# A change to a kernel

A Trainium2 kernel in raw Bass. Each change is traced through the code before it is run; then its result is given, and at the end why.

## The inputs

From the reference program:

~~~python
D_MODEL = 2048
BATCH = 1
SEQ = 256
DEPTH = 2
CHUNK = 64
Q_BLOCK = 128
SB_HEADS = 8
SB_HEAD_DIM = 128
SB_WIDTH = SB_HEADS * SB_HEAD_DIM
MLA_HEADS = 8
MLA_NOPE = 128
MLA_ROPE = 64
MLA_V = 128
MLA_Q_LORA = 768
MLA_KV_LORA = 512
ROPE_THETA = 10000.0
D_FF = 5632
CONV_WIDTH = 3
EPS = 1e-6
IN_SPLITS = [SB_WIDTH, SB_WIDTH, SB_WIDTH, MLA_Q_LORA, MLA_KV_LORA, MLA_ROPE, D_MODEL, D_MODEL]
IN_COLS = int(sum(IN_SPLITS))
kernel_name = "hybrid_stickbreak_mla_convffn"
_drawn_inputs = setup_inputs
def setup_inputs(seed: int = 0) -> dict:
    key = jax.random.key(seed)
    ks = jax.random.split(key, 20)
    f32 = jnp.float32
    def w(k, shape, fan_in):
        return jax.random.normal(k, shape, f32) * (fan_in ** -0.5)
    def gain(k, shape):
        return 1.0 + 0.02 * jax.random.normal(k, shape, f32)
    return {
        "x": jax.random.normal(ks[0], (BATCH, SEQ, D_MODEL), f32),
        "norm1_g": gain(ks[1], (DEPTH, D_MODEL)),
        "w_in": w(ks[2], (DEPTH, D_MODEL, IN_COLS), D_MODEL),
        "b_gate": 0.02 * jax.random.normal(ks[3], (DEPTH, 2 * D_MODEL), f32),
        "q_norm_g": gain(ks[4], (DEPTH, MLA_Q_LORA)),
        "w_uq": w(ks[5], (DEPTH, MLA_Q_LORA, MLA_HEADS * (MLA_NOPE + MLA_ROPE)), MLA_Q_LORA),
        "kv_norm_g": gain(ks[6], (DEPTH, MLA_KV_LORA)),
        "w_ukv": w(ks[7], (DEPTH, MLA_KV_LORA, MLA_HEADS * (MLA_NOPE + MLA_V)), MLA_KV_LORA),
        "w_proj_sb": w(ks[8], (DEPTH, SB_WIDTH, D_MODEL), SB_WIDTH),
        "w_proj_mla": w(ks[9], (DEPTH, MLA_HEADS * MLA_V, D_MODEL), MLA_HEADS * MLA_V),
        "w_out": w(ks[10], (DEPTH, D_MODEL, D_MODEL), D_MODEL),
        "norm2_g": gain(ks[11], (DEPTH, D_MODEL)),
        "w_up": w(ks[12], (DEPTH, D_MODEL, 2 * D_FF), D_MODEL),
        "conv_w": w(ks[13], (DEPTH, CONV_WIDTH, 2 * D_FF), CONV_WIDTH),
        "conv_b": 0.02 * jax.random.normal(ks[14], (DEPTH, 2 * D_FF), f32),
        "w_down": w(ks[15], (DEPTH, D_FF, D_MODEL), D_FF),
        "final_g": gain(ks[16], (D_MODEL,)),
    }
def setup_inputs(seed=0):
    import zlib
    import numpy as np
    out = dict(_drawn_inputs(seed))
    spreads = {}
    factors = {'norm1_g': 4.087,
     'b_gate': 8.0,
     'q_norm_g': 8.0,
     'kv_norm_g': 8.0,
     'norm2_g': 2.808,
     'conv_b': 2.821,
     'final_g': 2.899}
    for name, (base, spread) in spreads.items():
        noise = np.random.default_rng([zlib.crc32(name.encode()), seed]).standard_normal(out[name].shape)
        drawn = base * np.exp(spread * noise) if base else spread * noise
        out[name] = __import__('jax').numpy.asarray(drawn.astype(out[name].dtype))
    for name, factor in factors.items():
        out[name] = (out[name] * factor).astype(out[name].dtype)
    return out
~~~

## The kernel

This version passes the check below. Parts that the changes do not touch are left out, as marked.

~~~python
from contextlib import ExitStack, contextmanager
import numpy as np
import concourse.bass as bass
from concourse import mybir
F32 = mybir.dt.float32
F32R = mybir.dt.float32r
ALU = mybir.AluOpType
ACT = mybir.ActivationFunctionType
AX = mybir.AxisListType
P = 128
L = 2
D = 2048
S = 256
DT = D // P
HEADS = 8
ROPE = 64
CQ, CKV = 768, 512
CQT, CKVT = CQ // P, CKV // P
FF = 5632
EPS = 1e-6
SB_SCALE = float(P) ** -0.5
MLA_SCALE = float(P + ROPE) ** -0.5
MASKED = -1e38
PARTS = (4, 4, 3)
RAW = 4
HIS = 4
AHEAD = 3
BANKS = 4
HALVES = 480
TILES = 272
CHUNKS = L * HALVES // 2
FIRST_HALVES = ((0, 1), (2,), (), ())
HALF_CREDIT = 8
TILE_CREDIT = 4
ACT_CREDIT = 4
ONE_UP = 1
N1, N2, CG, BG, CONV = 0, 16, 32, 42, 74
PCOLS = CONV + 32 * sum(PARTS)
COS, SIN, KEEP, SBNEG, MNEG, TRI, NEG, ONE, EYE = 0, 256, 512, 896, 1280, 1664, 1792, 1920, 2048
CCOLS = 2176
class Count:
    def __init__(self):
        self.const, self.terms = 0, []
    def at(self, k=0, div=1, mul=1, plus=0):
        v = ((self.const + k) // div) * mul + plus
        for reg, per in self.terms:
            assert per % div == 0
            v = reg * (per // div * mul) + v
        return v
    def up(self, n=1):
        self.const += n
@contextmanager
def loop(eng, trips, *counts):
    with eng.Fori(0, trips) as i:
        began = [c.const for c, _ in counts]
        for c, per in counts:
            c.terms.append((i, per))
        yield i
        for (c, per), b in zip(counts, began):
            assert c.const - b == per, (c.const - b, per)
            c.terms.pop()
            c.const = b + trips * per
def blocked(nk, nm, kb=4):
    return [(m, k) for b in range(0, nk, kb) for m in range(nm) for k in range(b, b + kb)]
def trunk(nc, x_in, stream, params, consts, y_out):
    ctx = ExitStack()
    with ctx:
        top = [16384]
        def at(name, shape, dt, offset):
            return nc.alloc_sbuf_tensor_at(name, shape, dt, offset=offset)
        def new(name, shape, dt=F32):
            o = top[0]
            size = 4 * int(np.prod(shape[1:]))
            top[0] = o + (size + 31) // 32 * 32
            return at(name, shape, dt, o), o
        x, _ = new("x", [P, DT, S])
        h, _ = new("h", [P, DT, 2 * S], F32R)
        raw, o = new("raw", [P, RAW, 16, P])
        lo = at("lo", [P, RAW, 16, P], F32R, o)
        hi, _ = new("hi", [P, HIS, 8, P], F32R)
# ... lines 81 to 94 left out
        qr, _ = new("qr", [P, HEADS // 2, S])
        kr, _ = new("kr", [P, S])
        mv, r5 = new("mv", [P, 2, 1024])
        psb = at("psb", [P, 4, S], F32, r5)
        pmla = at("pmla", [P, 4, S], F32, r5 + 4 * 4 * S)
        k_st, _ = new("k_st", [P, S])
        v_st, _ = new("v_st", [P, 2, P])
        qn_st, o = new("qn_st", [P, S])
        swap = at("swap", [P, S], F32, o)
        qr_st, _ = new("qr_st", [P, S])
        mv_st, _ = new("mv_st", [P, 2, P])
        tmp, _ = new("tmp", [P, 2, S])
        sp, o = new("sp", [P, 384])
        rstd_kv = at("rstd_kv", [P, S + 2], F32, o)
        wgt, o = new("wgt", [P, 384])
        sqsum = at("sqsum", [P, S], F32, o)
        prob, o = new("prob", [P, 384])
        probT, _ = new("probT", [P, 384])
        sq = at("sq", [P, 2, S], F32, o)
        rstd, _ = new("rstd", [P, S + 2])
        rstd_q, _ = new("rstd_q", [P, 2])
        cst, _ = new("cst", [P, CCOLS])
        par, _ = new("par", [P, L * PCOLS + DT])
        norms, _ = new("norms", [P, BG])
        bias8, _ = new("bias8", [P, 8])
        gain4, _ = new("gain4", [P, 4])
        taps_g, _ = new("taps_g", [P, 16])
        taps_v, _ = new("taps_v", [P, 16])
        stat, _ = new("stat", [P, 8])
        assert top[0] <= 229344, top[0]
        def c_(a, n=P):
            return cst[:, a:a + n]
        def bank(name):
            return ctx.enter_context(nc.psum_tensor(name, [P, 512], F32))
        res = [bank(f"res{b}") for b in range(BANKS)]
        p_sb, p_ml, p_tr, p_st = bank("p_sb"), bank("p_ml"), bank("p_tr"), bank("p_st")
        def sem(name):
            return ctx.enter_context(nc.semaphore(name))
        landed = [sem(f"landed{s}") for s in range(RAW)]
        hi_done = sem("hi_done")
        split_done = sem("split_done")
        halves_used = sem("halves_used")
        tiles_done = sem("tiles_done")
        tmp_ready = sem("tmp_ready")
        tiles_free = sem("tiles_free")
        gain1_in, par_in, cst_in, y_out_sem = sem("gain1_in"), sem("par_in"), sem("cst_in"), sem("y_out_sem")
        x_landed = [sem(f"x_landed{q}") for q in range(4)]
        x_done = sem("x_done")
        y_gained, y_done = sem("y_gained"), sem("y_done")
        dve_step, act_step, pool_step = sem("dve_step"), sem("act_step"), sem("pool_step")
        sq_ready = sem("sq_ready")
        sq_added = sem("sq_added")
# ... lines 147 to 152 left out
        c_hi, c_ready = sem("c_hi"), sem("c_ready")
        gain_in = sem("gain_in")
        rope_done = sem("rope_done")
        bias_in = sem("bias_in")
        taps_in = sem("taps_in")
        k_staged, staged = sem("k_staged"), sem("staged")
        z_done, ln_done, sp_ready, p_done = sem("z_done"), sem("ln_done"), sem("sp_ready"), sem("p_done")
        logw_ready, w_ready, osb_done = sem("logw_ready"), sem("w_ready"), sem("osb_done")
        osb_hi, osb_free = sem("osb_hi"), sem("osb_free")
        s_done, max_ready, exp_done, prob_ready = sem("s_done"), sem("max_ready"), sem("exp_done"), sem("prob_ready")
        tr_done, tr_copied, om_done = sem("tr_done"), sem("tr_copied"), sem("om_done")
        om_hi, om_free = sem("om_hi"), sem("om_free")
        sig_done, psb_gated, mix_f32, mix_hi, mix_ready = (
# ... lines 166 to 168 left out
        SCALED = 16 + 11 + HEADS + 2 * DT + 2 * (FF // P)
        SUMS = 4
        SQUARES = CKVT + CQT + 2 * DT
        block = ctx.enter_context(nc.Block())
        @block.sync
        def _(sp_):
            sp_.dma_start(par[:, 0:DT], params[:, 0:DT]).then_inc(gain1_in, 16)
            for s in range(RAW):
                for q in ((0,), (1,), (2, 3), ())[s]:
                    sp_.dma_start(x[:, 4 * q:4 * q + 4, :], x_in[:, 4 * q:4 * q + 4, :]).then_inc(x_landed[q], 16)
                sp_.dma_start(raw[:, s, :, :], stream[s]).then_inc(landed[s], 16)
            sp_.dma_start(cst[:, :], consts).then_inc(cst_in, 16)
            sp_.dma_start(par[:, DT:], params[:, DT:]).then_inc(par_in, 16)
            with sp_.Fori(0, CHUNKS // RAW - 1) as i:
                for s in range(RAW):
                    sp_.wait_ge(halves_used, i * (2 * RAW) + (2 * s + 3 + HALF_CREDIT))
                    sp_.dma_start(raw[:, s, :, :], stream[i * RAW + (RAW + s)]).then_inc(landed[s], 16)
            for s in range(2):
                sp_.wait_ge(halves_used, 2 * (CHUNKS + s) - 2 * RAW + 3 + HALF_CREDIT)
                sp_.dma_start(raw[:, s, :, :], stream[CHUNKS + s]).then_inc(landed[s], 16)
            for q, ready, number in ((0, x_done, 1), (3, y_done, 1), (1, x_done, 2), (2, x_done, 3)):
                sp_.wait_ge(ready, number)
                sp_.dma_start(y_out[:, 4 * q:4 * q + 4, :], x[:, 4 * q:4 * q + 4, :]).then_inc(y_out_sem, 16)
            sp_.wait_ge(y_out_sem, 64)
            for s in range(RAW):
                sp_.wait_ge(landed[s], 16 * (CHUNKS // RAW + (s < 2)))
        @block.tensor
        def _(pe):
            U, T, HD = Count(), Count(), Count()
            pe.sem_inc(halves_used, HALF_CREDIT)
            for started in (z_done, om_done, sum_done):
                pe.sem_inc(started, ONE_UP)
            def half_ready():
                pe.wait_ge(split_done, U.at(1))
            def w_tile(idx):
                u = U.const
                return hi[:, u % HIS, idx, :], lo[:, u // 2 % RAW, 8 * (u % 2) + idx, :]
            def gemm(seq, nk, moving, ready=None, last_tile_inc=1, last_half_inc=1):
                for s, (m, k) in enumerate(seq):
# ... lines 208 to 219 left out
                    if idx == 7 or end:
                        a.then_inc(halves_used, last_half_inc if end else 1)
                        U.up(last_half_inc if end else 1)
                    if k == nk - 1:
                        b.then_inc(tiles_done, last_tile_inc if end else 1)
            def gemm_tokens(nk, acts, ready=None):
                for kp in range(nk // 2):
# ... lines 227 to 248 left out
                T.up(2)
            def norm_sum(number, squares, tokens=False, features=True):
                pe.wait_ge(sq_added, squares)
                pe.wait_ge(rstd_ready, number + ONE_UP)
                if tokens:
                    for b in range(2):
                        done = pe.matmul(p_st[:, S + b:S + b + 1], sqsum[:, b * P:b * P + P], c_(ONE, 1),
                                         start=(b == 0), stop=True, skip_group_check=True)
                if features:
                    done = pe.matmul(p_st[:, 0:S], c_(ONE), sqsum[:, :], start=not tokens, stop=True,
                                     skip_group_check=True)
                done.then_inc(sum_done, 1)
            def H(k):
                return h[:, k, :]
            def C(k):
                return chl[:, k, :]
            def B(k):
                return blend[:, k, :]
            def attention_scores(i, e):
# ... lines 268 to 271 left out
                pe.matmul(p_sb[:, S:384], k_st[:, P:S], q[:, P:S], start=False, stop=True,
                          skip_group_check=True).then_inc(z_done, 1)
                pe.wait_ge(staged, HD.at(1))
                pe.wait_ge(om_free, HD.at() + ONE_UP)
# ... lines 276 to 278 left out
                pe.matmul(p_ml[:, 0:P], qr_st[r, 0:P], kr[r, 0:P], start=False, stop=True, skip_group_check=True)
                pe.matmul(p_ml[:, P:384], qn_st[:, P:S], kn, start=False, stop=False, skip_group_check=True)
                pe.matmul(p_ml[:, P:384], qr_st[r, P:S], kr[r, :], start=False, stop=True,
                          skip_group_check=True).then_inc(s_done, 1)
            def attention_weights():
                pe.wait_ge(sp_ready, HD.at(1))
                pe.matmul(p_sb[:, 0:S], c_(TRI), sp[:, 0:S], start=False, stop=True, skip_group_check=True)
                pe.matmul(p_sb[:, P:S], c_(NEG), sp[:, S:384], start=False, stop=True, skip_group_check=True)
                pe.matmul(p_sb[:, S:384], c_(TRI), sp[:, S:384], start=False, stop=True,
                          skip_group_check=True).then_inc(p_done, 1)
                pe.wait_ge(prob_ready, HD.at(1))
                for b in range(3):
                    t = pe.transpose(p_tr[:, b * P:b * P + P], prob[:, b * P:b * P + P], c_(EYE))
                t.then_inc(tr_done, 1)
            def attention_values():
                pe.wait_ge(w_ready, HD.at(1))
                pe.matmul(p_sb[:, 0:S], v_st[:, 0, :], wgt[:, 0:S], start=True, stop=True, skip_group_check=True)
                pe.matmul(p_sb[:, P:S], v_st[:, 1, :], wgt[:, S:384], start=False, stop=True,
                          skip_group_check=True).then_inc(osb_done, 1)
                pe.wait_ge(tr_copied, HD.at(1))
                pe.matmul(p_ml[:, 0:S], mv_st[:, 0, :], probT[:, 0:S], start=True, stop=True, skip_group_check=True)
                pe.matmul(p_ml[:, P:S], mv_st[:, 1, :], probT[:, S:384], start=False, stop=True,
                          skip_group_check=True).then_inc(om_done, 1)
                HD.up()
            four = blocked(16, 4)
            with loop(pe, L, (U, HALVES), (T, TILES), (HD, HEADS)) as l:
                def first_h(k):
                    pe.wait_ge(h_ready, l * (2 * DT) + (k + 4))
                def second_h(k):
                    pe.wait_ge(h_ready, l * (2 * DT) + (DT + k + 4))
# ... lines 309 to 352 left out
                with loop(pe, 4, (U, 8), (T, 4)):
                    gemm(four, 16, B, lambda k: pe.wait_ge(mix_ready, l * DT + (k + 4)))
                    T.up(4)
                done = 0
# ... lines 357 to 370 left out
                    def ffn_in(k, done=done):
                        pe.wait_ge(ffn_ready, l * (FF // P) + (done + k + 4 + ACT_CREDIT))
# ... lines 373 to 382 left out
            norm_sum(L * SUMS, L * SQUARES + DT)
        @block.scalar
        def _(act):
            U, T, HD, N, G, FT, FG, FP, SQ, W, X = (Count() for _ in range(11))
            def split(k=AHEAD):
                u = U.const + k
                if u % 2 == 0:
                    act.wait_ge(landed[u // 2 % RAW], U.at(k, 8, 16, 16))
                act.wait_ge(halves_used, U.at(k + 1 - HIS + HALF_CREDIT))
                act.activation(hi[:, u % HIS, :, :], raw[:, u // 2 % RAW, 8 * (u % 2):8 * (u % 2) + 8, :],
                               ACT.Copy).then_inc(hi_done, 1)
            def halves(n):
                for _ in range(n):
                    split()
                    U.up()
            def take(last=1):
                act.wait_ge(tiles_done, T.at(1))
                act.wait_ge(tiles_free, T.at(3))
                act.activation(tmp[:, T.const % 2, :], res[T.const % BANKS][:, S:2 * S], ACT.Copy).then_inc(tmp_ready, last)
                T.up(last)
            def root(n, dst, src, factor=1.0):
                act.wait_ge(sum_done, N.at(1) + ONE_UP)
                act.activation(dst, src, ACT.Sqrt, scale=1.0 / (n * factor ** 2), bias=EPS / factor ** 2).then_inc(root_ready, 1)
                N.up()
            def square(src):
                act.wait_ge(sq_added, SQ.at(-1))
                act.activation(sq[:, SQ.const % 2, :], src, ACT.Square).then_inc(sq_ready, 1)
                SQ.up()
            def flat(t):
                return t.rearrange("p a t -> p (a t)")
            STEP = Count()
# ... lines 414 to 417 left out
            for q in range(4):
                act.wait_ge(x_landed[q], 16)
                for k in range(4 * q, 4 * q + 4):
                    act.activation(h[:, k, 0:S], x[:, k, :], ACT.Copy, scale=par[:, N1 + k:N1 + k + 1]).then_inc(h_hi, 1)
                for k in FIRST_HALVES[q]:
                    split(k)
            with loop(act, L, (U, HALVES), (T, TILES), (HD, HEADS), (N, SUMS), (G, DT), (FT, 2 * FF // P),
                      (FG, FF // P), (FP, FF // P), (SQ, SQUARES), (STEP, ACT_STEPS), (W, SCALED), (X, 2 * DT)) as l:
                def four_tiles(after_split=None):
                    for pair in range(2):
                        split()
                        if after_split and pair == 0:
                            after_split()
                        take()
                        take()
                        U.up()
                halves(4)
                act.activation(stat[:, 6:7], par[:, 0:1], ACT.Sqrt)
                halves(2)
                act.wait_ge(scaled, W.at() + ONE_UP)
                four_tiles(lambda: root(D, rstd[:, :], p_st[:, 0:S + 2]))
                W.up(4)
                with loop(act, 3, (U, 8), (T, 4), (W, 4)):
                    halves(6)
                    four_tiles()
                    W.up(4)
                def token_tiles(dst, cg, n, factor):
                    halves(n)
                    for blk in range(2):
                        act.wait_ge(tiles_done, T.at(1))
                        act.activation(dst[:, blk, 512 * cg:512 * cg + S], res[T.const % BANKS][:, 0:S], ACT.Copy,
                                       scale=factor[:, blk:blk + 1]).then_inc(tmp_ready, 1)
                        T.up()
                act.wait_ge(h_ready, X.at(DT))
                act.wait_ge(par_in, 16)
                act.activation(norms[:, N2:BG], par[:, bass.ds(l * PCOLS + N2, BG - N2)], ACT.Copy).then_inc(gain_in, 1)
                act.wait_ge(rstd_ready, N.at() + ONE_UP)
                for cg in range(2):
                    token_tiles(v, cg, 8, rstd[:, S:S + 2])
                def c_tiles(first, n):
                    for k in range(first, first + n):
                        W.up()
                        act.wait_ge(scaled, W.at() + ONE_UP)
                        square(craw[:, k, :])
                        act.wait_ge(gain_in, l * 2 + 1)
                        hi_of = act.activation(chl[:, k, 0:S], craw[:, k, :], ACT.Copy, scale=norms[:, CG + k:CG + k + 1])
                    hi_of.then_inc(c_hi, 1)
# ... lines 465 to 512 left out
                with loop(act, HEADS // 2, (U, 16), (T, 8), (HD, 2), (STEP, 4), (W, 8)) as i:
                    for e in range(2):
                        split()
                        U.up()
                        act.wait_ge(z_done, HD.at() + ONE_UP)
                        act.activation(k_st[:, :], flat(sbqk[:, bass.ds(i * 4 + 2 * e + 1, 1), :]), ACT.Copy,
                                       scale=SB_SCALE).then_inc(k_staged, 1)
# ... lines 520 to 523 left out
                        act.wait_ge(scaled, W.at() + ONE_UP)
                        act.wait_ge(z_done, HD.at(1) + ONE_UP)
                        act.activation(sp[:, :], p_sb[:, 0:384], ACT.Abs).then_inc(act_step, 1)
                        act.wait_ge(act_step, STEP.at(1))
                        act.activation(sp[:, :], sp[:, :], ACT.Exp, scale=-1.0).then_inc(act_step, 1)
                        act.wait_ge(act_step, STEP.at(2))
                        STEP.up(2)
                        act.activation(sp[:, :], sp[:, :], ACT.Ln, bias=1.0).then_inc(ln_done, 1)
                        split()
                        U.up()
                        act.wait_ge(max_ready, HD.at(1))
                        act.activation(prob[:, 0:P], prob[:, 0:P], ACT.Exp, bias=stat[:, 2:3], accum_out=stat[:, 4:5])
                        act.activation(prob[:, P:384], prob[:, P:384], ACT.Exp, bias=stat[:, 3:4],
                                       accum_out=stat[:, 5:6]).then_inc(exp_done, 1)
                        halves(2)
                        split()
                        act.wait_ge(logw_ready, HD.at(1))
                        act.activation(wgt[:, :], wgt[:, :], ACT.Exp).then_inc(w_ready, 1)
                        act.wait_ge(tr_done, HD.at(1))
                        act.activation(probT[:, :], p_tr[:, 0:384], ACT.Copy).then_inc(tr_copied, 1)
                        take()
                        take()
# ... lines 546 to 550 left out
                        act.wait_ge(osb_done, HD.at(1))
                        act.activation(flat(osb[:, bass.ds(i * 2 + e, 1), 0:S]), p_sb[:, 0:S], ACT.Copy).then_inc(osb_hi, 1)
                        act.wait_ge(om_done, HD.at(1) + ONE_UP)
                        act.activation(flat(omla[:, bass.ds(i * 2 + e, 1), 0:S]), p_ml[:, 0:S], ACT.Copy).then_inc(om_hi, 1)
                        HD.up()
                        W.up(4)
                def mixed(i, n):
                    for m in range(n, n + 2):
                        act.wait_ge(mix_f32, G.at(1))
                        act.activation(flat(blend[:, bass.ds(i * 4 + m, 1), 0:S]), pmla[:, m, :],
                                       ACT.Copy).then_inc(mix_hi, 1)
                        G.up()
                def sigmoids(i, n):
                    for m in range(n, n + 2):
                        for w in range(2):
                            sg = act.activation(sig[:, m, w * S:w * S + S], flat(gates[:, bass.ds(i * 8 + 2 * m + w, 1), :]),
                                                ACT.Sigmoid, bias=bias8[:, 2 * m + w:2 * m + w + 1])
                        sg.then_inc(sig_done, 1)
                def project(i, before):
# ... lines 570 to 573 left out
                    halves(1)
                    act.activation(bias8[:, :], par[:, bass.ds(l * PCOLS + i * 8 + BG, 8)], ACT.Copy).then_inc(act_step, 1)
                    STEP.up()
                    four_tiles()
# ... lines 578 to 597 left out
                def residual_tiles(i, next_norm, nhalves=6, gain=None, earlier=()):
                    def post(n):
                        for m in range(n, n + 2) if next_norm else ():
                            k = i * 4 + m
                            act.wait_ge(tiles_free, T.at(TILE_CREDIT - 1 + m - n))
                            square(flat(x[:, bass.ds(k, 1), :]))
                            g = gain4[:, m:m + 1] if gain is None else norms[:, gain + k:gain + k + 1]
                            act.activation(flat(h[:, bass.ds(k, 1), 0:S]), flat(x[:, bass.ds(k, 1), :]), ACT.Copy,
                                           scale=g).then_inc(h_hi, 1)
                            X.up()
                    for half in range(nhalves):
                        split()
                        if half < len(earlier):
                            earlier[half]()
                        U.up()
                    if next_norm and gain is None:
                        act.wait_ge(h_ready, X.at(DT))
                        act.activation(gain4[:, :], norms[:, bass.ds(i * 4 + N2, 4)], ACT.Copy).then_inc(act_step, 1)
                        STEP.up()
                    split()
                    take()
                    take()
                    U.up()
                    split()
                    if next_norm and gain is None:
                        act.wait_ge(act_step, STEP.at())
                    post(0)
                    take()
                    take()
                    U.up()
                    post(2)
# ... lines 629 to 633 left out
                def load_taps(dst, i, value, first):
                    act.wait_ge(conv_done, FT.at() + ONE_UP)
                    act.activation(dst[:, :], par[:, bass.ds(l * PCOLS + i * 32 + (CONV + 32 * first + 16 * value), 16)],
                                   ACT.Copy).then_inc(taps_in, 1)
                def tap2(m, dst, taps):
                    W.up()
                    act.wait_ge(scaled, W.at() + ONE_UP)
                    act.activation(dst[:, m, :], uconv[:, m, 2:2 + S], ACT.Identity, scale=taps[:, 4 * m + 2:4 * m + 3],
                                   bias=taps[:, 4 * m + 3:4 * m + 4]).then_inc(tap2_done, 1)
                    FT.up()
                def silu(m):
                    act.wait_ge(conv_done, FT.at(m - 3) + ONE_UP)
                    act.activation(fgate[:, m, :], fgate[:, m, :], ACT.Silu).then_inc(silu_done, 1)
                    FG.up()
                def product_hi(i, m):
                    act.wait_ge(ffn_f32, FP.at(1))
                    act.activation(flat(blend[:, bass.ds(i * 4 + m, 1), 0:S]), fgate[:, m, :], ACT.Copy).then_inc(ffn_hi, 1)
                    FP.up()
                def gate_group(i, first, part_start):
# ... lines 653 to 679 left out
                    U.up()
                def value_group(i, first, last=False):
                    split()
                    tap2(2, fgate, taps_g)
# ... lines 684 to 705 left out
                def last_taps():
                    tap2(2, fval, taps_v)
                    tap2(3, fval, taps_v)
                def last_products(i):
                    for m in range(4):
                        product_hi(i, m)
# ... lines 712 to 724 left out
                    else:
                        act.wait_ge(gain_in, l * 2 + 2)
                        for i in range(4):
                            residual_tiles(i, True, 4, N1, left if i == 0 else ())
            act.wait_ge(scaled, W.at() + ONE_UP)
            act.activation(stat[:, 6:7], cst[:, ONE:ONE + 1], ACT.Sqrt)
            act.wait_ge(h_ready, X.at(DT))
            for k in range(DT - 4, DT):
                y = act.activation(x[:, k, :], x[:, k, :], ACT.Copy, scale=norms[:, N1 + k:N1 + k + 1])
            y.then_inc(y_gained, 1)
            root(D, rstd[:, 0:S], p_st[:, 0:S])
        @block.vector
        def _(dve):
            U, T, HD, N, G, FT, FP, STEP, X = (Count() for _ in range(9))
            dve.sem_inc(tiles_free, TILE_CREDIT)
            dve.sem_inc(ffn_ready, ACT_CREDIT)
            for started in (osb_free, om_free, conv_done, rstd_ready):
                dve.sem_inc(started, ONE_UP)
            def flat(t):
                return t.rearrange("p a t -> p (a t)")
            def step(ins):
                ins.then_inc(dve_step, 1)
                STEP.up()
                dve.wait_ge(dve_step, STEP.at())
            def split(k=AHEAD):
                u = U.const + k
                part = slice(8 * (u % 2), 8 * (u % 2) + 8)
                dve.wait_ge(hi_done, U.at(k + 1))
                dve.tensor_tensor(lo[:, u // 2 % RAW, part, :], raw[:, u // 2 % RAW, part, :],
                                  hi[:, u % HIS, :, :].bitcast(F32), ALU.subtract).then_inc(split_done, 1)
            def halves(n):
                for _ in range(n):
                    split()
                    U.up()
            def join(dst, last=1):
                dve.wait_ge(tmp_ready, T.at(1))
                dve.tensor_tensor(dst, res[T.const % BANKS][:, 0:S], tmp[:, T.const % 2, :], ALU.add).then_inc(tiles_free, last)
                T.up(last)
            def make_rstd(dst):
                dve.wait_ge(root_ready, N.at(1))
                dve.reciprocal(dst, dst).then_inc(rstd_ready, 1)
                N.up()
            def low_h(k, gain):
                dve.wait_ge(h_hi, X.at(1))
                dve.scalar_tensor_tensor(out=flat(h[:, bass.ds(k, 1), S:2 * S]), in0=flat(x[:, bass.ds(k, 1), :]),
                                         scalar=gain, in1=flat(h[:, bass.ds(k, 1), 0:S].bitcast(F32)),
                                         op0=ALU.mult, op1=ALU.subtract).then_inc(h_ready, 1)
                X.up()
            dve.wait_ge(gain1_in, 16)
# ... lines 774 to 778 left out
            with loop(dve, L, (U, HALVES), (T, TILES), (HD, HEADS), (N, SUMS), (G, DT), (FT, 2 * FF // P),
                      (FP, FF // P), (STEP, DVE_STEPS), (X, 2 * DT)) as l:
                def four_tiles(dst, after_split=None):
                    for pair in range(2):
                        split()
                        if after_split and pair == 0:
                            after_split()
                        for m in range(2):
                            join(dst(2 * pair + m))
                        U.up()
                def qk(i, after_split=None):
                    halves(6)
                    four_tiles(lambda m: flat(sbqk[:, bass.ds(i * 4 + m, 1), :]), after_split)
# ... lines 792 to 794 left out
                def token_tiles(dst, cg, n, factor):
                    halves(n)
                    for blk in range(2):
                        dve.wait_ge(tmp_ready, T.at(1))
                        dve.tensor_scalar(dst[:, blk, 512 * cg + S:512 * cg + 2 * S], res[T.const % BANKS][:, S:2 * S],
                                          factor[:, blk:blk + 1], None, ALU.mult).then_inc(tiles_free, 1)
                        T.up()
                def low_c(first, n, number):
                    dve.wait_ge(c_hi, number)
                    for k in range(first, first + n):
                        ins = dve.scalar_tensor_tensor(out=chl[:, k, S:2 * S], in0=craw[:, k, :],
                                                       scalar=norms[:, CG + k:CG + k + 1],
                                                       in1=chl[:, k, 0:S].bitcast(F32), op0=ALU.mult, op1=ALU.subtract)
                    ins.then_inc(c_ready, 1)
# ... lines 809 to 845 left out
                with loop(dve, HEADS // 2, (U, 16), (T, 8), (HD, 2), (STEP, 2 * DVE_HEAD_STEPS)) as i:
                    for e in range(2):
                        def gate_tile(m):
                            join(flat(gates[:, bass.ds(i * 8 + 4 * e + m, 1), :]))
# ... lines 850 to 856 left out
                        step(dve.tensor_reduce(stat[:, 1:2], prob[:, P:384], AX.X, ALU.max))
                        dve.tensor_scalar(stat[:, 2:4], stat[:, 0:2], -1.0, None, ALU.mult).then_inc(max_ready, 1)
                        halves(1)
                        dve.wait_ge(ln_done, HD.at(1))
                        step(dve.scalar_tensor_tensor(out=sp[:, :], in0=p_sb[:, 0:384], scalar=0.0, in1=sp[:, :],
                                                      op0=ALU.max, op1=ALU.add))
                        dve.tensor_tensor(sp[:, :], sp[:, :], c_(KEEP, 384), ALU.mult).then_inc(sp_ready, 1)
                        halves(1)
                        dve.wait_ge(exp_done, HD.at(1))
                        step(dve.reciprocal(stat[:, 4:6], stat[:, 4:6]))
                        dve.tensor_scalar(prob[:, 0:P], prob[:, 0:P], stat[:, 4:5], None, ALU.mult)
                        dve.tensor_scalar(prob[:, P:384], prob[:, P:384], stat[:, 5:6], None, ALU.mult).then_inc(prob_ready, 1)
                        halves(1)
                        split()
                        dve.wait_ge(p_done, HD.at(1))
                        dve.scalar_tensor_tensor(out=wgt[:, :], in0=p_sb[:, 0:384], scalar=0.0, in1=c_(SBNEG, 384),
                                                 op0=ALU.min, op1=ALU.add).then_inc(logw_ready, 1)
# ... lines 874 to 880 left out
                        for out, o_hi, done, free in ((osb, osb_hi, p_sb, osb_free), (omla, om_hi, p_ml, om_free)):
                            dve.wait_ge(o_hi, HD.at(1))
                            o = out[:, bass.ds(i * 2 + e, 1), :]
                            dve.tensor_tensor(flat(o[:, :, S:2 * S]), done[:, 0:S], flat(o[:, :, 0:S].bitcast(F32)),
                                              ALU.subtract).then_inc(free, 1)
                        HD.up()
                def mix(n):
                    dve.wait_ge(sig_done, G.at(2))
                    dve.wait_ge(tiles_free, T.at(TILE_CREDIT))
                    dve.tensor_tensor(pmla[:, n, :], pmla[:, n, :], sig[:, n, S:2 * S], ALU.mult)
                    step(dve.tensor_tensor(pmla[:, n + 1, :], pmla[:, n + 1, :], sig[:, n + 1, S:2 * S], ALU.mult))
                    dve.wait_ge(psb_gated, G.at(2))
                    for m in range(n, n + 2):
                        dve.tensor_tensor(pmla[:, m, :], pmla[:, m, :], psb[:, m, :], ALU.add).then_inc(mix_f32, 1)
                def mix_lo(i, n):
                    for m in range(n, n + 2):
                        dve.wait_ge(mix_hi, G.at(1))
                        b = blend[:, bass.ds(i * 4 + m, 1), :]
                        dve.tensor_tensor(flat(b[:, :, S:2 * S]), pmla[:, m, :],
                                          flat(b[:, :, 0:S].bitcast(F32)), ALU.subtract).then_inc(mix_ready, 1)
                        G.up()
                def project(i, before):
                    split()
                    if before:
                        mix(2)
                    U.up()
                    split()
                    if before:
                        mix_lo(i - 1, 2)
                    U.up()
                    four_tiles(lambda m: psb[:, m, :])
                    halves(2)
                    split()
                    if before:
                        dve.wait_ge(mix_ready, G.at())
                    join(pmla[:, 0, :])
                    join(pmla[:, 1, :])
# ... lines 918 to 927 left out
                def residual_tiles(i, next_norm, nhalves=6, gain=None, earlier=()):
                    def pair(n):
                        xs = [flat(x[:, bass.ds(i * 4 + n + e, 1), :]) for e in range(2)]
                        for e in range(2):
                            dve.wait_ge(tmp_ready, T.at(1 + e))
                            added = dve.tensor_tensor(xs[e], xs[e], tmp[:, (T.const + e) % 2, :], ALU.add)
                        step(added)
                        for e in range(2):
                            dve.tensor_tensor(xs[e], res[T.const % BANKS][:, 0:S], xs[e], ALU.add).then_inc(tiles_free, 1)
                            T.up()
                    def low(n):
                        for m in range(n, n + 2) if next_norm else ():
                            low_h(i * 4 + m, gain4[:, m:m + 1] if gain is None else norms[:, gain + 4 * i + m:gain + 4 * i + m + 1])
                    for half in range(nhalves):
                        split()
                        if half < len(earlier):
                            earlier[half]()
                        U.up()
                    split()
                    pair(0)
                    U.up()
                    split()
                    low(0)
                    pair(2)
                    U.up()
                    low(2)
# ... lines 954 to 957 left out
                def convs(n, dst, taps):
                    def tap(m, back):
                        return dve.scalar_tensor_tensor(out=dst[:, m, :], in0=uconv[:, m, 2 - back:2 - back + S],
                                                        scalar=taps[:, 4 * m + 2 - back:4 * m + 3 - back],
                                                        in1=dst[:, m, :], op0=ALU.mult, op1=ALU.add)
                    dve.wait_ge(tap2_done, FT.at(1))
                    tap(n, 1)
                    dve.wait_ge(tap2_done, FT.at(2))
                    step(tap(n + 1, 1))
                    for m in range(n, n + 2):
                        tap(m, 2).then_inc(conv_done, 1)
                    FT.up(2)
                def product_lo(i, m):
                    dve.wait_ge(ffn_hi, FP.at(1))
                    b = blend[:, bass.ds(i * 4 + m, 1), :]
                    dve.tensor_tensor(flat(b[:, :, S:2 * S]), fgate[:, m, :], flat(b[:, :, 0:S].bitcast(F32)),
                                      ALU.subtract).then_inc(ffn_ready, 1)
                    FP.up()
                def group_tiles(dst, taps, after_split=None):
                    split()
                    if after_split:
                        after_split()
                    join(uconv[:, 0, 2:2 + S])
                    join(uconv[:, 1, 2:2 + S])
                    U.up()
                    split()
                    convs(0, dst, taps)
                    join(uconv[:, 2, 2:2 + S])
                    join(uconv[:, 3, 2:2 + S])
                    U.up()
# ... lines 988 to 1001 left out
                def value_group(last=False):
                    split()
                    convs(2, fgate, taps_g)
                    U.up()
                    halves(5)
                    group_tiles(fval, taps_v)
                    if not last:
                        convs(2, fval, taps_v)
                def last_convs():
                    convs(2, fval, taps_v)
                def last_products(i, n):
                    for m in range(n, n + 2):
                        product_lo(i, m)
                def second_rstd():
                    make_rstd(rstd[:, 0:S])
# ... lines 1017 to 1039 left out
        def _(pool):
            SQ, N, HD, G, STEP, T, W, FP = (Count() for _ in range(8))
            pool.sem_inc(scaled, ONE_UP)
            def flat(t):
                return t.rearrange("p a t -> p (a t)")
            def step(ins):
                ins.then_inc(pool_step, 1)
                STEP.up()
                pool.wait_ge(pool_step, STEP.at())
            def scale(t, factor, last=1):
                pool.wait_ge(tiles_free, T.at(1 + TILE_CREDIT))
                pool.tensor_tensor(t, t, factor[:, 0:S], ALU.mult).then_inc(scaled, 1)
                T.up(last)
                W.up()
# ... lines 1054 to 1066 left out
            def rotate(t):
                for q in range(0, P, 32):
                    o = q ^ 32
                    step(pool.tensor_tensor(swap[q:q + 32, :], t[o:o + 32, :], cst[o:o + 32, SIN:SIN + S], ALU.mult))
                step(pool.tensor_tensor(t, t, c_(COS, S), ALU.mult))
                pool.tensor_tensor(t, t, swap[:, :], ALU.add).then_inc(rope_done, 1)
# ... lines 1073 to 1082 left out
            with loop(pool, L, (SQ, SQUARES), (N, SUMS), (HD, HEADS), (G, DT), (STEP, POOL_STEPS), (T, TILES),
# ... lines 1084 to 1119 left out
                        def head_cols(t, b):
                            return t[:, b, bass.ds(i * (2 * P) + e * P, P)]
# ... lines 1122 to 1144 left out
                def group():
                    for m in range(4):
                        scale(uconv[:, m, 2:2 + S], rstd)
                def products():
                    for m in range(4):
                        pool.wait_ge(silu_done, FP.at(1))
                        pool.wait_ge(conv_done, FP.at(0, 4, 8, 4 + m + 1 + ONE_UP))
                        pool.tensor_tensor(fgate[:, m, :], fgate[:, m, :], fval[:, m, :], ALU.mult).then_inc(ffn_f32, 1)
                        FP.up()
                for groups in PARTS:
# ... lines 1155 to 1168 left out
ACT_STEPS = 2 * HEADS + 4 + 4
DVE_HEAD_STEPS = 4
DVE_STEPS = HEADS * DVE_HEAD_STEPS + DT // 2 + DT // 2 + 1 + FF // P + 3 * DT // 2
POOL_STEPS = 5 * 5
def stat_seed(cst):
    return cst[:, ONE:ONE + 1]
def _tiles(w):
    k, m = w.shape
    return w.reshape(k // P, P, m // P, P).transpose(0, 2, 1, 3)
def _blocked(w, kb=4, nm=4):
    t = _tiles(w)
    out = []
    for m0 in range(0, t.shape[1], nm):
        for k0 in range(0, t.shape[0], kb):
            out.append(t[k0:k0 + kb, m0:m0 + nm].transpose(1, 0, 2, 3).reshape(-1, P, P))
    return np.concatenate(out)
def _rows(w):
    t = _tiles(w)
    return np.concatenate([t[:, m:m + 4].reshape(-1, P, P) for m in range(0, t.shape[1], 4)])
# ... lines 1188 to 1190 left out
    pair = lambda a, b: np.stack([a.reshape(len(a), -1, P), b.reshape(len(b), -1, P)], 2).reshape(len(a), -1)
# ... lines 1192 to 1214 left out
def _consts():
    c = np.zeros((P, CCOLS), np.float32)
    inv = 1.0 / (np.float32(10000.0) ** (np.arange(0, ROPE, 2, dtype=np.float32) / np.float32(ROPE)))
    ang = np.arange(S, dtype=np.float32)[:, None] * inv[None, :].astype(np.float32)
    c[:, COS:COS + S] = np.tile(np.cos(ang).T, (4, 1))
    c[:, SIN:SIN + S] = np.tile(np.concatenate([np.sin(ang).T, -np.sin(ang).T]), (2, 1))
    p, f = np.arange(P)[:, None], np.arange(P)[None, :]
    keep = (p < f).astype(np.float32)
    seen = f // 64 <= p // 64
    for b in (0, 2):
        c[:, KEEP + b * P:KEEP + b * P + P] = keep
        c[:, SBNEG + b * P:SBNEG + b * P + P] = np.where(keep > 0, 0, MASKED)
        c[:, MNEG + b * P:MNEG + b * P + P] = np.where(seen, 0, MASKED)
    c[:, KEEP + P:KEEP + 2 * P] = 1
    c[:, TRI:TRI + P] = np.where(p >= f, -1, 0)
    c[:, NEG:NEG + P] = -1
    c[:, ONE:ONE + P] = 1
    c[:, EYE:EYE + P] = np.eye(P)
    return c
def kernel(x, norm1_g, w_in, b_gate, q_norm_g, w_uq, kv_norm_g, w_ukv, w_proj_sb, w_proj_mla, w_out,
# ... lines 1235 to 1238 left out
    stream = np.zeros((CHUNKS + 2, P, 16, P), a[0].dtype)
    for l in range(L):
        stream[l * HALVES // 2:(l + 1) * HALVES // 2] = _layer_stream(*(t[l] for t in a))
    def cols(t):
        return np.asarray(t).reshape(-1, P).T
# ... lines 1244 to 1253 left out
    args = [nc.dram_tensor(n, t.shape, F32, kind="ExternalInput").ap() for n, t in ins.items()]
    y = nc.dram_tensor("y_t", (P, DT, S), F32, kind="ExternalOutput").ap()
# ... lines 1256 to 1260 left out
~~~

## The check

Each version is built for the chip and then run in the instruction-level simulator with its race detector on. The run must end, and the outputs must be finite and agree with the reference within bounds. A version can fail by a data race, a semaphore race, a deadlock, NaN or inf, wrong values, a read of memory that it has not written, or a refusal by the build. The simulator fills memory that was never written with NaN and refuses most reads of bytes that still belong to an earlier tile.

## Change 1, to the kernel above

~~~diff
--- before.py
+++ after.py
@@ -36,8 +36,8 @@
 ONE_UP = 1
 N1, N2, CG, BG, CONV = 0, 16, 32, 42, 74
 PCOLS = CONV + 32 * sum(PARTS)
-COS, SIN, KEEP, SBNEG, MNEG, TRI, NEG, ONE, EYE = 0, 256, 512, 896, 1280, 1664, 1792, 1920, 2048
-CCOLS = 2176
+COS, SIN, KEEP, SBNEG, MNEG, TRI, NEG, ONE, EYE = 0, 256, 512, 768, 1152, 1536, 1664, 1792, 1920
+CCOLS = 2048
 class Count:
     def __init__(self):
         self.const, self.terms = 0, []
@@ -105,8 +105,10 @@
         mv_st, _ = new("mv_st", [P, 2, P])
         tmp, _ = new("tmp", [P, 2, S])
         sp, o = new("sp", [P, 384])
+        sp_lo = at("sp_lo", [P, 384], F32R, o)
         rstd_kv = at("rstd_kv", [P, S + 2], F32, o)
         wgt, o = new("wgt", [P, 384])
+        sp_hi = at("sp_hi", [P, 384], F32R, o)
         sqsum = at("sqsum", [P, S], F32, o)
         prob, o = new("prob", [P, 384])
         probT, _ = new("probT", [P, 384])
@@ -114,6 +116,7 @@
         rstd, _ = new("rstd", [P, S + 2])
         rstd_q, _ = new("rstd_q", [P, 2])
         cst, _ = new("cst", [P, CCOLS])
+        suffix, _ = new("suffix", [P, 2 * P], F32R)
         par, _ = new("par", [P, L * PCOLS + DT])
         norms, _ = new("norms", [P, BG])
         bias8, _ = new("bias8", [P, 8])
@@ -137,6 +140,7 @@
         tiles_done = sem("tiles_done")
         tmp_ready = sem("tmp_ready")
         tiles_free = sem("tiles_free")
+        first_half_in = sem("first_half_in")
         gain1_in, par_in, cst_in, y_out_sem = sem("gain1_in"), sem("par_in"), sem("cst_in"), sem("y_out_sem")
         x_landed = [sem(f"x_landed{q}") for q in range(4)]
         x_done = sem("x_done")
@@ -156,7 +160,8 @@
         bias_in = sem("bias_in")
         taps_in = sem("taps_in")
         k_staged, staged = sem("k_staged"), sem("staged")
-        z_done, ln_done, sp_ready, p_done = sem("z_done"), sem("ln_done"), sem("sp_ready"), sem("p_done")
+        z_done, ln_done, p_done = sem("z_done"), sem("ln_done"), sem("p_done")
+        sp_f32, sp_hi_done, sp_ready = sem("sp_f32"), sem("sp_hi_done"), sem("sp_ready")
         logw_ready, w_ready, osb_done = sem("logw_ready"), sem("w_ready"), sem("osb_done")
         osb_hi, osb_free = sem("osb_hi"), sem("osb_free")
         s_done, max_ready, exp_done, prob_ready = sem("s_done"), sem("max_ready"), sem("exp_done"), sem("prob_ready")
@@ -176,7 +181,11 @@
             for s in range(RAW):
                 for q in ((0,), (1,), (2, 3), ())[s]:
                     sp_.dma_start(x[:, 4 * q:4 * q + 4, :], x_in[:, 4 * q:4 * q + 4, :]).then_inc(x_landed[q], 16)
-                sp_.dma_start(raw[:, s, :, :], stream[s]).then_inc(landed[s], 16)
+                if s == 0:
+                    sp_.dma_start(raw[:, 0, 0:8, :], stream[0, :, 0:8, :]).then_inc(first_half_in, 16)
+                    sp_.dma_start(raw[:, 0, 8:16, :], stream[0, :, 8:16, :]).then_inc(landed[0], 16)
+                else:
+                    sp_.dma_start(raw[:, s, :, :], stream[s]).then_inc(landed[s], 16)
             sp_.dma_start(cst[:, :], consts).then_inc(cst_in, 16)
             sp_.dma_start(par[:, DT:], params[:, DT:]).then_inc(par_in, 16)
             with sp_.Fori(0, CHUNKS // RAW - 1) as i:
@@ -190,6 +199,7 @@
                 sp_.wait_ge(ready, number)
                 sp_.dma_start(y_out[:, 4 * q:4 * q + 4, :], x[:, 4 * q:4 * q + 4, :]).then_inc(y_out_sem, 16)
             sp_.wait_ge(y_out_sem, 64)
+            sp_.wait_ge(first_half_in, 16)
             for s in range(RAW):
                 sp_.wait_ge(landed[s], 16 * (CHUNKS // RAW + (s < 2)))
         @block.tensor
@@ -282,10 +292,12 @@
                           skip_group_check=True).then_inc(s_done, 1)
             def attention_weights():
                 pe.wait_ge(sp_ready, HD.at(1))
-                pe.matmul(p_sb[:, 0:S], c_(TRI), sp[:, 0:S], start=False, stop=True, skip_group_check=True)
-                pe.matmul(p_sb[:, P:S], c_(NEG), sp[:, S:384], start=False, stop=True, skip_group_check=True)
-                pe.matmul(p_sb[:, S:384], c_(TRI), sp[:, S:384], start=False, stop=True,
-                          skip_group_check=True).then_inc(p_done, 1)
+                tri, neg = suffix[:, 0:P], suffix[:, P:2 * P]
+                for part in (sp_hi, sp_lo):
+                    pe.matmul(p_sb[:, 0:S], tri, part[:, 0:S], start=False, stop=True, skip_group_check=True)
+                    pe.matmul(p_sb[:, P:S], neg, part[:, S:384], start=False, stop=True, skip_group_check=True)
+                    last = pe.matmul(p_sb[:, S:384], tri, part[:, S:384], start=False, stop=True, skip_group_check=True)
+                last.then_inc(p_done, 1)
                 pe.wait_ge(prob_ready, HD.at(1))
                 for b in range(3):
                     t = pe.transpose(p_tr[:, b * P:b * P + P], prob[:, b * P:b * P + P], c_(EYE))
@@ -386,7 +398,11 @@
             U, T, HD, N, G, FT, FG, FP, SQ, W, X = (Count() for _ in range(11))
             def split(k=AHEAD):
                 u = U.const + k
-                if u % 2 == 0:
+                if k == 0:
+                    act.wait_ge(first_half_in, 16)
+                elif k == 1:
+                    act.wait_ge(landed[0], 16)
+                elif u % 2 == 0:
                     act.wait_ge(landed[u // 2 % RAW], U.at(k, 8, 16, 16))
                 act.wait_ge(halves_used, U.at(k + 1 - HIS + HALF_CREDIT))
                 act.activation(hi[:, u % HIS, :, :], raw[:, u // 2 % RAW, 8 * (u % 2):8 * (u % 2) + 8, :],
@@ -436,6 +452,7 @@
                 halves(2)
                 act.wait_ge(scaled, W.at() + ONE_UP)
                 four_tiles(lambda: root(D, rstd[:, :], p_st[:, 0:S + 2]))
+                act.activation(suffix[:, :], cst[:, TRI:TRI + 2 * P], ACT.Copy)
                 W.up(4)
                 with loop(act, 3, (U, 8), (T, 4), (W, 4)):
                     halves(6)
@@ -535,6 +552,8 @@
                         act.activation(prob[:, 0:P], prob[:, 0:P], ACT.Exp, bias=stat[:, 2:3], accum_out=stat[:, 4:5])
                         act.activation(prob[:, P:384], prob[:, P:384], ACT.Exp, bias=stat[:, 3:4],
                                        accum_out=stat[:, 5:6]).then_inc(exp_done, 1)
+                        act.wait_ge(sp_f32, HD.at(1))
+                        act.activation(sp_hi[:, :], sp[:, :], ACT.Copy).then_inc(sp_hi_done, 1)
                         halves(2)
                         split()
                         act.wait_ge(logw_ready, HD.at(1))
@@ -728,11 +747,11 @@
                             residual_tiles(i, True, 4, N1, left if i == 0 else ())
             act.wait_ge(scaled, W.at() + ONE_UP)
             act.activation(stat[:, 6:7], cst[:, ONE:ONE + 1], ACT.Sqrt)
+            root(D, rstd[:, 0:S], p_st[:, 0:S])
             act.wait_ge(h_ready, X.at(DT))
             for k in range(DT - 4, DT):
                 y = act.activation(x[:, k, :], x[:, k, :], ACT.Copy, scale=norms[:, N1 + k:N1 + k + 1])
             y.then_inc(y_gained, 1)
-            root(D, rstd[:, 0:S], p_st[:, 0:S])
         @block.vector
         def _(dve):
             U, T, HD, N, G, FT, FP, STEP, X = (Count() for _ in range(9))
@@ -860,8 +879,12 @@
                         dve.wait_ge(ln_done, HD.at(1))
                         step(dve.scalar_tensor_tensor(out=sp[:, :], in0=p_sb[:, 0:384], scalar=0.0, in1=sp[:, :],
                                                       op0=ALU.max, op1=ALU.add))
-                        dve.tensor_tensor(sp[:, :], sp[:, :], c_(KEEP, 384), ALU.mult).then_inc(sp_ready, 1)
+                        diagonal = sp[:, :].rearrange("p (b t) -> p b t", b=3)[:, 0:3:2, :]
+                        keep = c_(KEEP, S).rearrange("p (b t) -> p b t", b=2)
+                        dve.tensor_tensor(diagonal, diagonal, keep, ALU.mult).then_inc(sp_f32, 1)
                         halves(1)
+                        dve.wait_ge(sp_hi_done, HD.at(1))
+                        dve.tensor_tensor(sp_lo[:, :], sp[:, :], sp_hi[:, :].bitcast(F32), ALU.subtract).then_inc(sp_ready, 1)
                         dve.wait_ge(exp_done, HD.at(1))
                         step(dve.reciprocal(stat[:, 4:6], stat[:, 4:6]))
                         dve.tensor_scalar(prob[:, 0:P], prob[:, 0:P], stat[:, 4:5], None, ALU.mult)
@@ -908,7 +931,11 @@
                     if before:
                         mix_lo(i - 1, 2)
                     U.up()
-                    four_tiles(lambda m: psb[:, m, :])
+                    for pair in range(2):
+                        join(psb[:, 2 * pair, :])
+                        join(psb[:, 2 * pair + 1, :])
+                        split()
+                        U.up()
                     halves(2)
                     split()
                     if before:
@@ -1221,11 +1248,10 @@
     p, f = np.arange(P)[:, None], np.arange(P)[None, :]
     keep = (p < f).astype(np.float32)
     seen = f // 64 <= p // 64
+    c[:, KEEP:KEEP + 2 * P] = np.tile(keep, 2)
     for b in (0, 2):
-        c[:, KEEP + b * P:KEEP + b * P + P] = keep
         c[:, SBNEG + b * P:SBNEG + b * P + P] = np.where(keep > 0, 0, MASKED)
         c[:, MNEG + b * P:MNEG + b * P + P] = np.where(seen, 0, MASKED)
-    c[:, KEEP + P:KEEP + 2 * P] = 1
     c[:, TRI:TRI + P] = np.where(p >= f, -1, 0)
     c[:, NEG:NEG + P] = -1
     c[:, ONE:ONE + P] = 1
~~~

### Trace

1. Hunks in order.
 - Constants: KEEP shrinks from 384 to 256 columns, later offsets move down, and CCOLS becomes 2048.
 - SBUF: `sp_lo` (F32R) is placed on `sp`, `sp_hi` (F32R) on `wgt`, and `suffix` [P, 256] F32R is new.
 - Semaphores: `first_half_in`, `sp_f32` and `sp_hi_done` are new.
 - Sync: chunk 0 is loaded as two DMAs, and a final wait is added.
 - PE: `attention_weights` runs six F32R matmuls into `p_sb`.
 - ACT: `split` has cases for k = 0 and 1, `suffix` is written once a layer, `sp_hi` once a head, and the last `root` moves up.
 - DVE: the diagonal blocks of `sp` are masked, `sp_lo` is formed, and joins come before splits in `project`.
 - Host: `_consts` follows the new layout.

2. Is the constant map consistent? COS 0..256, SIN 256..512, KEEP 512..768, SBNEG 768..1152, MNEG 1152..1536, TRI 1536..1664, NEG 1664..1792, ONE 1792..1920, EYE 1920..2048. These neither overlap nor exceed CCOLS. The slice `cst[:, TRI:TRI + 2 * P]` covers TRI and NEG. The only printed KEEP reader now takes S = 256 columns. `np.tile(keep, 2)` is 128 by 256. SBNEG and MNEG keep their zero middle block.

3. Does the mask keep its meaning? `sp` viewed as b=3, sliced `0:3:2`, gives blocks 0 and 2. The former middle KEEP block was 1, so leaving block 1 alone is the same product. Both operands are [128, 2, 128] SBUF and start at partition 0, so the quadrant warning for two-input VectorE instructions does not apply.

4. Space: `suffix` adds 1024 bytes per partition and `cst` loses 512, net 512. The total cannot be formed because lines 81 to 94 are left out; growth is small.

5. Can ACT read chunk 0 too early? In the prologue U is 0 and k runs 0, 1, 2; every later printed call uses AHEAD = 3, so the new branches fire only there. k=0 waits `first_half_in` 16, the increment of the DMA filling indices 0:8. k=1 waits `landed[0]` 16, the DMA filling 8:16. k=2 gives u=2, `landed[1]`, ((0+2)//8)*16+16 = 16. At u=8 the target is `landed[0]` 32. The refill of slot 0 waits `halves_used` 0+3+8 = 11, so three halves are used before it is issued; two DMAs never share `landed[0]` in flight. The last sync wait on `landed[0]` keeps its count because only one of the two halves increments it.

6. Who writes `suffix` before PE reads it? ACT does, after `four_tiles` in the first group of each layer. Later ACT issues `sp_hi` with `sp_hi_done`; DVE waits for it, then posts `sp_ready`, on which PE waits. The Trainium skill's PSUM page gives ScalarE a strict FIFO queue, and the completion-triggered `sp_hi_done` belongs to a later ACT instruction.
 In layer 1 the rewrite follows ACT's own `logw_ready` waits of layer 0, each behind `p_done`, so PE's old reads are over.

7. Is `cst` loaded when ACT copies it? The root passed to `four_tiles` waits `sum_done` at 1 + ONE_UP = 2. That increment follows a PE matmul reading `c_(ONE)`. PE's own wait for `cst_in` is not printed, but that read must already follow the load, and the root precedes the copy on ACT.

8. Trace head 0 of the split. ACT posts `ln_done`; DVE runs the max-add with `step`, then masks and posts `sp_f32` = 1. ACT waits 1, copies `sp` to `sp_hi`, posts `sp_hi_done` = 1. DVE waits 1 and subtracts into `sp_lo` on exactly the bytes of `sp`: same start, step and width, so in-place elementwise. The wait also covers the mask write, since `sp_hi_done` follows `sp_f32`. The subtract reads `sp_hi` bitcast to F32, as `lo` does with `hi`. Head 4 uses `HD.at(1)` = 5, and head 7 uses 8; each semaphore rises once a head.

9. Do the aliases collide? `sp_hi` is over `wgt`. The previous head's `wgt` is last read by PE before `osb_done`, and ACT waits `osb_done` before ending that head. DVE next writes `wgt` after `p_done`, which is on the last of the six matmuls; TensorE completes matmuls in order, so both parts have been read. DVE's own read of `sp_hi` precedes `sp_ready`, hence `p_done`. `sqsum` also shares these bytes. Its PE norm readers precede this head's scores if the left-out PE order is the natural one, and `sp_hi` follows this head's `z_done`. That order is not fully printed.

10. Are the F32R matmuls legal and right? Both operands are F32R, and all three tensors are written under that name: `suffix` and `sp_hi` by ACT, `sp_lo` by DVE. TRI and NEG hold only 0 and -1. hi plus lo restores `sp` closely. All six use `start=False`, adding to scores already in columns 0:384 of one bank; the score lines are partly left out but their columns are unchanged.

11. Could `sp_ready` now deadlock? It has moved behind DVE `halves(1)`. That split needs ACT's corresponding `hi_done`, and ACT needs `halves_used`, while PE may sit in `attention_weights`. Formerly the same DVE half came before `prob_ready`, which PE awaits in the same function with no gemm between. So the same weight halves are demanded at the same PE position. ACT's `sp_f32` wait comes before its `halves(2)`, but DVE posts `sp_f32` before requesting the half that follows it. The half requested before `ln_done` is supplied by ACT's split between `ln_done` and `max_ready`. No cycle is visible.

12. Does join-before-split in `project` starve PE? At half u, DVE has split through u+2. Tiles ending at half u need `split_done` u+1, already posted. ACT's split of u+3 needs only halves through u-1 used; its `take` then feeds the join. DVE still makes two splits and two `U.up` calls. Pair 1 at u+1 is served likewise. `psb` reuse stays behind DVE's `mix(2)` reads. The rest of `project` is left out.

13. Final root: does moving it before `h_ready` race? The final PE sum depends on ACT squares, all earlier in program order, so ACT can wait for it. The `scaled` wait stays before the write to `rstd`. ACT's x writes remain behind `h_ready`, which protects DVE's low-part reads. `rstd_ready` can now precede `y_gained`; a consumer of x tiles 12..15 must wait on `y_gained` itself. That consumer is left out; the dedicated semaphore is consistent with such a wait but does not prove it.

14. Forecast: the printed lines yield no fault. The riskiest new access is ACT's write of `sp_hi` over `wgt`, closed by `act.wait_ge(osb_done, HD.at(1))` and by `p_done` on the last matmul. Residual risk lies in the unseen final x scaling, where a data race would come first, and in the unformed space total. A pass is expected.

Verdict before the run: it passes the check (chance of passing: 82 in 100).

### Result

The version passed the check.

## Why change 1 passed

A near version read memory that it had not written, or went out of bounds:

~~~text
RuntimeError: Attempt to read data for sbuf tensor cst_91 (id: 48) accessed memory that's potentially conflicting with
  - suffix_92 (line 70, 
~~~

From that version to this one:

~~~diff
--- before.py
+++ after.py
@@ -37,6 +37,6 @@
 N1, N2, CG, BG, CONV = 0, 16, 32, 42, 74
 PCOLS = CONV + 32 * sum(PARTS)
-COS, SIN, KEEP, SBNEG, MNEG, TRI, NEG, ONE, EYE = 0, 256, 512, 896, 1280, 1664, 1792, 1920, 2048
-CCOLS = 2176
+COS, SIN, KEEP, SBNEG, MNEG, TRI, NEG, ONE, EYE = 0, 256, 512, 768, 1152, 1536, 1664, 1792, 1920
+CCOLS = 2048
 class Count:
     def __init__(self):
@@ -116,6 +116,6 @@
         rstd, _ = new("rstd", [P, S + 2])
         rstd_q, _ = new("rstd_q", [P, 2])
-        cst, o = new("cst", [P, CCOLS])
-        suffix = at("suffix", [P, 2 * P], F32R, o + 4 * TRI)
+        cst, _ = new("cst", [P, CCOLS])
+        suffix, _ = new("suffix", [P, 2 * P], F32R)
         par, _ = new("par", [P, L * PCOLS + DT])
         norms, _ = new("norms", [P, BG])
@@ -880,5 +880,7 @@
                         step(dve.scalar_tensor_tensor(out=sp[:, :], in0=p_sb[:, 0:384], scalar=0.0, in1=sp[:, :],
                                                       op0=ALU.max, op1=ALU.add))
-                        dve.tensor_tensor(sp[:, :], sp[:, :], c_(KEEP, 384), ALU.mult).then_inc(sp_f32, 1)
+                        diagonal = sp[:, :].rearrange("p (b t) -> p b t", b=3)[:, 0:3:2, :]
+                        keep = c_(KEEP, S).rearrange("p (b t) -> p b t", b=2)
+                        dve.tensor_tensor(diagonal, diagonal, keep, ALU.mult).then_inc(sp_f32, 1)
                         halves(1)
                         dve.wait_ge(sp_hi_done, HD.at(1))
@@ -1247,9 +1249,8 @@
     keep = (p < f).astype(np.float32)
     seen = f // 64 <= p // 64
+    c[:, KEEP:KEEP + 2 * P] = np.tile(keep, 2)
     for b in (0, 2):
-        c[:, KEEP + b * P:KEEP + b * P + P] = keep
         c[:, SBNEG + b * P:SBNEG + b * P + P] = np.where(keep > 0, 0, MASKED)
         c[:, MNEG + b * P:MNEG + b * P + P] = np.where(seen, 0, MASKED)
-    c[:, KEEP + P:KEEP + 2 * P] = 1
     c[:, TRI:TRI + P] = np.where(p >= f, -1, 0)
     c[:, NEG:NEG + P] = -1
~~~

The easiest place to break is the second layer. ACT runs `act.activation(suffix[:, :], cst[:, TRI:TRI + 2 * P], ACT.Copy)` inside the layer loop, so with `L = 2` it reads TRI and NEG twice. This version gives the copy its own bytes, `suffix, _ = new("suffix", [P, 2 * P], F32R)`. Trip 1 therefore writes nothing into `cst`, and trip 2 reads bytes that only the `consts` load wrote.

The near version put it on its own source, `suffix = at("suffix", [P, 2 * P], F32R, o + 4 * TRI)`. The first copy then leaves those 1024 bytes per partition as `suffix`, and the next read of them under the name `cst` is refused. The message names `cst_91` as the tensor read and `suffix_92` as the conflicting one. It does not name the instruction; the layer-1 copy is the likely reader.

The rule comes from the message and the stated check: most reads under a name whose bytes now belong to another tensor are refused. The values are only 0 and -1, so a chip would likely reread the same numbers; not run.

`sp_lo` on `sp` and `sp_hi` on `wgt` also alias. There the new name is written before its reads, and `sp` and `wgt` are rewritten in each head before they are read again.

The trace in hindsight. The forecast was right. Step 6 comes nearest to the deciding place: it follows the layer-1 rewrite of `suffix` and closes PE's old reads through `p_done`. It never asks whether the layer-1 read of `cst` still finds its own bytes; the separate allocation noted in steps 1 and 4 is what answers that. The result settles the space total of step 4 and, for the simulator, the `sqsum` order of step 9 and the consumer of `y_gained` in step 13. Steps 7, 9, 11, 12 and 13 rested partly on left-out lines: the PE wait for `cst_in`, the norm and score order, the unprinted splits, the rest of `project` and the final scaling.

To carry over. When a change makes a typed copy of a constant inside a loop, check that the copy has bytes of its own, or that nothing reads those bytes under the source name again before they are rewritten under that name.
